# A change to a kernel

A Trainium2 kernel in raw Bass. Each change is traced through the code before it is run; then its result is given, and at the end why.

## The inputs

From the reference program:

~~~python
D_MODEL = 1024
BATCH = 1
SEQ = 512
DEPTH = 1
D_A = 512
HEAD_DIM_A = 128
N_HEADS_A = D_A // HEAD_DIM_A
CHUNK_A = 64
N_HEADS_B = 8
HEAD_DIM_B = 64
D_B = N_HEADS_B * HEAD_DIM_B
IDX_HEADS = 8
IDX_DIM = 64
TOPK_MAX = 256
Q_BLOCK = 128
N_BUCKETS = 32
MAX_DISTANCE = 128
ALPHA = (2 * DEPTH) ** 0.25
BETA = (8 * DEPTH) ** -0.25
LN_EPS = 1e-5
RMS_EPS = 1e-6
SPLITS = [D_A, D_A, D_A, D_A, D_B, D_B, D_B, D_B, IDX_HEADS * IDX_DIM, IDX_DIM, IDX_HEADS, D_MODEL, D_MODEL]
N_IN = sum(SPLITS)
kernel_name = "hgrn2_dsa_gated_hybrid_deepnorm"
_drawn_inputs = setup_inputs
def setup_inputs(seed: int = 0) -> dict:
    key = jax.random.key(seed)
    ks = jax.random.split(key, 12)
    f32 = jnp.float32
    x = jax.random.normal(ks[0], (BATCH, SEQ, D_MODEL), f32)
    w_in = jax.random.normal(ks[1], (DEPTH, D_MODEL, N_IN), f32) * D_MODEL ** -0.5
    b_in = jax.random.normal(ks[2], (DEPTH, N_IN), f32) * 0.02
    w_up_a = jax.random.normal(ks[3], (DEPTH, D_A, D_MODEL), f32) * (D_A ** -0.5) * BETA
    w_up_b = jax.random.normal(ks[4], (DEPTH, D_B, D_MODEL), f32) * (D_B ** -0.5) * BETA
    w_out = jax.random.normal(ks[5], (DEPTH, D_MODEL, D_MODEL), f32) * (D_MODEL ** -0.5) * BETA
    lb_logits = jax.random.normal(ks[6], (DEPTH, D_A), f32) * 0.5
    norm_a_g = 1.0 + 0.02 * jax.random.normal(ks[7], (DEPTH, D_A), f32)
    rel_bias = jax.random.normal(ks[8], (N_BUCKETS, N_HEADS_B), f32) * 0.5
    ln_g = 1.0 + 0.02 * jax.random.normal(ks[9], (DEPTH, D_MODEL), f32)
    ln_b = 0.02 * jax.random.normal(ks[10], (DEPTH, D_MODEL), f32)
    return {"x": x, "w_in": w_in, "b_in": b_in, "w_up_a": w_up_a, "w_up_b": w_up_b, "w_out": w_out,
            "lb_logits": lb_logits, "norm_a_g": norm_a_g, "rel_bias": rel_bias, "ln_g": ln_g, "ln_b": ln_b}
def setup_inputs(seed=0):
    import zlib
    import numpy as np
    out = dict(_drawn_inputs(seed))
    spreads = {}
    factors = {'b_in': 8.0,
     'w_up_b': 2.876,
     'norm_a_g': 8.0,
     'rel_bias': 8.0,
     'ln_g': 2.845,
     'ln_b': 2.92}
    for name, (base, spread) in spreads.items():
        noise = np.random.default_rng([zlib.crc32(name.encode()), seed]).standard_normal(out[name].shape)
        drawn = base * np.exp(spread * noise) if base else spread * noise
        out[name] = __import__('jax').numpy.asarray(drawn.astype(out[name].dtype))
    for name, factor in factors.items():
        out[name] = (out[name] * factor).astype(out[name].dtype)
    return out
~~~

## The kernel

This version passes the check below. Parts that the changes do not touch are left out, as marked.

~~~python
from contextlib import ExitStack
import numpy as np
import concourse.bass as bass
from concourse import mybir
F32 = mybir.dt.float32
F32R = mybir.dt.float32r
I32 = mybir.dt.int32
ALU = mybir.AluOpType
ACT = mybir.ActivationFunctionType
P = 128
D_MODEL, SEQ, DEPTH = 1024, 512, 1
D_A = D_B = 512
HEADS_A, HEADS_B, HEADS_I = 4, 8, 8
# ... lines 14 to 17 left out
KT = D_MODEL // P
TB = SEQ // P
UW = 256
# ... lines 21 to 30 left out
         "gb0", "gb1", "up0", "gb2", "up1", "gb3", "up2", "up3"]
NMAIN = len(UNITS)
NOUT = 4
NU = NMAIN + NOUT
COLUMNS = {"qa": 0, "fa": 512, "ia": 1024, "za": 1536, "qb": 2048, "kb": 2560, "vb": 3072, "zb": 3584,
           "qi": 4096, "ki": 4608, "wi": 4672, "ga": 4680, "gb": 5704}
WKI = 64 + HEADS_I
NPROJ = [sum(n != "kiwi" and not n.startswith("up") for n in UNITS[:u]) for u in range(NMAIN + 1)]
DOTS = [(b, h) for b in range(1, TB) for h in range(HEADS_I)]
ITEMS = [(b, 4 * g + h) for g in range(2) for b in range(TB) for h in range(4)]
GROUPS = [(g, b) for g in range(2) for b in range(TB)]
QK0 = len(DOTS)
TREE0 = QK0 + len(ITEMS)
N_CONSTS = 6
T5W = 3 * P
TREE = [("diag", 0), ("lv", 0), ("lv", 1), ("lv", 2), ("128", 0),
        ("lv", 3), ("256", 0), ("lv", 4), ("256", 1), ("lv", 5), ("lv", 6)]
NTREE = len(TREE)
Q_DOTS = 4 * 3
Q_ITEM = [39 + 2 * (i // 2) if i < 16 else 55 + 4 * ((i - 16) // 2) // 3 for i in range(len(ITEMS))]
Q_GROUP = [Q_ITEM[4 * n + 3] + 4 for n in range(len(GROUPS))]
Q_PREP = (64, 68)
Q_NEAR = (72, 78)
Q_TREE = (73, 82)
TREE_AT = (0, 1, 1, 2, 3, 3, 4, 4, 5, 5, 6)
# ... lines 56 to 61 stand in the diff
FAR_COPIES = [sum(b >= 2 and h % 4 < 2 for b, h in ITEMS[:i + 1]) for i in range(len(ITEMS))]
def topk_rounds():
    plan = {}
    for b, first, per in ((1, 18, 1.8), (2, 27, 1.8), (3, 36, 1.8)):
        for r in range(ROUNDS):
            plan.setdefault(first + int(r / per), []).append((b, r))
    return plan
def hybrid_kernel(nc, x_t, x_tok, w_units, w_kiwi, b_cols, b_ia, b_vb, lb_cols, g_cols, rel_bias,
                  ln_g, ln_b, one_hot, ident, causal, tree_masks, out):
    with ExitStack() as ctx:
        def sb(name, shape, dt=F32, stack=ctx):
            return stack.enter_context(nc.sbuf_tensor(name, shape, dt))
        def sem(name):
            return ctx.enter_context(nc.semaphore(name))
        sb("align", [P, (ALIGNED - DMA_SCRATCH - CONST_BYTES) // 4])
        x_hi, x_lo = (sb(n, [P, KT, SEQ], F32R) for n in ("x_hi", "x_lo"))
        w_raw = sb("w_raw", [P, 2, KT * UW])
        w_hi, w_lo = (sb(n, [P, 2, KT, UW], F32R) for n in ("w_hi", "w_lo"))
        z_a = sb("z_a", [P, HEADS_A, SEQ])
        z_b = sb("z_b", [P, HEADS_B // 2, SEQ])
        U1 = 78 * 1024 + 512
        with ExitStack() as s:
            k_hi2, k_lo2 = sb("k_hi2", [P, SEQ], F32R, s), sb("k_lo2", [P, SEQ], F32R, s)
            with ExitStack() as s2:
                q_hl = sb("q_hl", [P, HEADS_I, SEQ], F32R, s2)
# ... lines 87 to 91 left out
            with ExitStack() as s2:
                kiwi_raw = sb("kiwi_raw", [P, KT, WKI], stack=s2)
                kiwi_hi, kiwi_lo = (sb(n, [P, KT, WKI], F32R, s2) for n in ("kiwi_hi", "kiwi_lo"))
# ... lines 95 to 116 left out
        with ExitStack() as s:
            o_hi, o_lo = (sb(n, [P, 8, SEQ], F32R, s) for n in ("o_hi", "o_lo"))
            m_hi, m_lo = (sb(n, [P, KT, SEQ], F32R, s) for n in ("m_hi", "m_lo"))
            g_b = sb("g_b", [P, 4, SEQ], stack=s)
            mix = sb("mix", [P, 2, SEQ], stack=s)
        with ExitStack() as s:
            y_sb = sb("y_sb", [P, TB, D_MODEL], stack=s)
        sb("over", [P, U1 // 4])
        with ExitStack() as s:
            v_a = sb("v_a", [P, TB, D_A], stack=s)
            gate_a = sb("gate_a", [P, KT, SEQ], stack=s)
        with ExitStack() as s:
            hot_sb, table = sb("hot_sb", [BUCKETS, T5W], stack=s), sb("table", [HEADS_B, T5W], stack=s)
            rel_sb = sb("rel_sb", [BUCKETS, HEADS_B], stack=s)
            sb("under", [P, 2048 - 2 * T5W - HEADS_B], stack=s)
            x_raw = sb("x_raw", [P, KT, SEQ], stack=s)
        with ExitStack() as s:
            ln_gb = sb("ln_gb", [P, 2, D_MODEL], stack=s)
            x_res = sb("x_res", [P, TB, D_MODEL], stack=s)
        sb("over_2", [P, 6 * 1024])
        k_c = sb("k_c", [P, 2, 2 * SEQ])
        id_sb = sb("id_sb", [P, P])
        causal_sb = sb("causal_sb", [P, P])
        ones_sb = sb("ones_sb", [P, P])
        masks_sb = sb("masks_sb", [P, (len(LEVELS) - 2) * 16 + 32], I32)
        att_d = sb("att_d", [P, 2, TB, 32])
        bias = sb("bias", [P, 2 * NMAIN])
        bias_q = sb("bias_q", [P, 2 * NMAIN])
        bias_ia, bias_vb = sb("bias_ia", [P, D_A]), sb("bias_vb", [P, D_B])
        w_idx = sb("w_idx", [P, TB, HEADS_I])
        lb = sb("lb", [P, 7, HEADS_A])
        g_a = sb("g_a", [P, HEADS_A])
        eps = sb("eps", [P, 2])
# ... lines 150 to 161 stand in the diff
        first_in = [sem(f"first_in{j}") for j in range(KT // 2)]
        early_in = sem("early_in")
        kiwi_hi_done, kiwi_lo_done, first_hi_done, first_lo_done = (
            sem(n) for n in ("kiwi_hi_done", "kiwi_lo_done", "first_hi_done", "first_lo_done"))
        k_hi_done, q_hi_done, wi_done, kiwi_out, k_twice = (
            sem(n) for n in ("k_hi_done", "q_hi_done", "wi_done", "kiwi_out", "k_twice"))
        kiwi_in, wi_turned = sem("kiwi_in"), sem("wi_turned")
        consts_in, table_in, row_out, t5_in = sem("consts_in"), sem("table_in"), sem("row_out"), sem("t5_in")
        t5_done, logit_far = sem("t5_done"), sem("logit_far")
        ln_in = sem("ln_in")
        res_in = [sem(f"res_in{t}") for t in range(TB)]
        y_out = sem("y_out")
        table_full, table_done = sem("table_full"), sem("table_done")
        pool_set, bias_q_done = sem("pool_set"), sem("bias_q_done")
        lb_step, lb_exp, lb_log, dve_step = (sem(n) for n in ("lb_step", "lb_exp", "lb_log", "dve_step"))
        x_hi_done, x_lo_done = sem("x_hi_done"), sem("x_lo_done")
        hi_done, lo_done, lo_dve = sem("hi_done"), sem("lo_done"), sem("lo_dve")
        part_done = sem("part_done")
        proj_out = [sem(f"proj_out{j}") for j in range(2)]
        log_full, log_out = sem("log_full"), [sem(f"log_out{j}") for j in range(2)]
        turn_full, turn_out = sem("turn_full"), [sem(f"turn_out{j}") for j in range(2)]
        pv_done, recur_done = sem("pv_done"), sem("recur_done")
        out_out = [sem(f"out_out{j}") for j in range(2)]
        up_out = [sem(f"up_out{j}") for j in range(4)]
        w_idx_done, relu_used, pen_done = sem("w_idx_done"), sem("relu_used"), sem("pen_done")
        logit_pre, exp_done, rcp_done, norm_done = (sem(n) for n in ("logit_pre", "exp_done", "rcp_done", "norm_done"))
        z_sig, gate_a_done = sem("z_sig"), sem("gate_a_done")
        f_dve, f_act, cum_done, k_done = (sem(n) for n in ("forget_dve", "forget_act", "cum_done", "k_done"))
        seg_decay, rl_done, near_done = sem("seg_decay"), sem("rl_done"), sem("near_done")
        reset_set, far_done = sem("reset_set"), sem("far_done")
        dist_end, dist_done = sem("dist_end"), sem("dist_done")
        att_zero, att_done = sem("att_zero"), sem("att_done")
        fac_done, qk_done = sem("fac_done"), sem("qk_done")
        sq_done, rms_done, branch_a = (sem(n) for n in ("sq_done", "rms_done", "branch_a"))
        o_hi_done, o_lo_done = sem("o_hi_done"), sem("o_lo_done")
        mix_done, m_hi_done, m_lo_done = (sem(n) for n in ("mix_done", "m_hi_done", "m_lo_done"))
# ... lines 198 to 203 stand in the diff
            return kiwi_raw if u == 0 else w_raw[:, u % 2, :].rearrange("p (k n) -> p k n", k=KT)
        def split_target(u, kiwi, over_x, ring):
            if u == 0:
                return kiwi
            if NMAIN <= u < NMAIN + 2:
                c = (u - NMAIN) * UW
                return over_x[:, :, c:c + UW]
            return ring[:, u % 2, :, :]
        def wait_split_target(eng, u):
            gb3, up2, up3 = (UNITS.index(n) for n in ("gb3", "up2", "up3"))
            last = {NMAIN: gb3, NMAIN + 1: gb3, NMAIN + 2: up2, NMAIN + 3: up3}.get(u, u - 2)
            if last >= 1:
                eng.wait_ge(part_done, parts(last, 1))
        def parts(u, i):
            return 2 * u + i if u else 1
        def wait_lo(eng, u, n):
            if u < 2:
                eng.wait_ge((kiwi_lo_done, first_lo_done)[u], n)
            elif u in LO_DVE:
                eng.wait_ge(lo_dve, 4 * LO_DVE.index(u) + n)
            else:
                eng.wait_ge(lo_done, 4 * (u - 2 - sum(d < u for d in LO_DVE)) + n)
        def wait_hi(eng, u, j):
            if u == 0:
# ... lines 228 to 247 left out
        def rows(h):
            return slice(64 * (h % 2), 64 * (h % 2) + 64)
        def queries(b):
            return slice(b * P, b * P + P)
# ... lines 252 to 274 left out
        def merged_at(q):
            part = part_out_at(q)
            return part[1] if part and part[0] == "up" else None
# ... lines 278 to 284 left out
        def _(sp):
            def load_half(u, a):
                c = slice(a * KT // 2 * UW, (a + 1) * KT // 2 * UW)
                sp.dma_start(w_raw[:, u % 2, c], w_units[u - 1][:, c]).then_inc(w_in[u % 2][a], 16)
            for k in range(KT):
                sp.dma_start(x_raw[:, k, :], x_t[:, k, :]).then_inc(x_in[k], 16)
                if k in FIRST_BEHIND:
                    j = FIRST_BEHIND.index(k)
                    c = slice(2 * j * UW, 2 * j * UW + 2 * UW)
                    sp.dma_start(w_raw[:, 1, c], w_units[0][:, c]).then_inc(first_in[j], 16)
            for u in range(2, NU):
                if u >= 3:
                    wait_lo(sp, u - 2, 4)
                for a in range(2):
                    load_half(u, a)
                if u == 3:
                    sp.wait_ge(table_done, 1)
                    sp.dma_start(t5_row, table[:]).then_inc(row_out, 16)
                if u == 5:
                    sp.wait_ge(row_out, 16)
                    slid = bass.AP(t5_row.tensor, t5_row.offset, [[1, P], [T5W, HEADS_B], [1, 2 * P]])
                    sp.dma_start(t5_turned[:], slid).then_inc(t5_in, 16)
            sp.wait_ge(recur_done, HEADS_A)
            sp.dma_start(ln_gb[:, 0, :], ln_g.partition_broadcast(P)).then_inc(ln_in, 16)
            sp.dma_start(ln_gb[:, 1, :], ln_b.partition_broadcast(P)).then_inc(ln_in, 16)
            sp.wait_ge(mix_done, KT)
# ... lines 311 to 321 stand in the diff
                nc.tensor.matmul(dst, a_hi, b_hi, start=first, stop=False)
                nc.tensor.matmul(dst, a_hi, b_lo, start=False, stop=False)
                return nc.tensor.matmul(dst, a_lo, b_hi, start=False, stop=last)
            def wait_piece(u, k):
                if k % 2 == 0:
                    wait_lo(pe, u, k // 2 + 1)
            def wait_bank(u, i):
                if NPROJ[u]:
                    pe.wait_ge(proj_out[i], NPROJ[u])
            def quarter_f(u, i, j):
                if j == 0:
                    wait_bank(u, i)
                c = slice(i * P, i * P + P)
                for k in range(4 * j, 4 * j + 4):
                    if i == 0:
                        wait_piece(u, k)
                    mm = split_product(proj_bank[i][:], w_hi[:, u % 2, k, c], w_lo[:, u % 2, k, c],
                                       x_hi[:, k, :], x_lo[:, k, :], k == 0, k == KT - 1)
                if j == 1:
                    mm.then_inc(part_done, 1)
            def opening():
                def kiwi(k):
                    dst, first, last = kiwi_bank[0:WKI, :], k == 0, k == KT - 1
                    wait_piece(0, k)
                    pe.wait_ge(x_hi_done, k + 1)
# ... lines 347 to 350 left out
                def first_qi(i, k):
                    wait_piece(1, k)
                    c = slice(i * P, i * P + P)
                    return split_product(proj_bank[i][:], w_hi[:, 1, k, c], w_lo[:, 1, k, c],
                                         x_hi[:, k, :], x_lo[:, k, :], k == 0, k == KT - 1)
                for k in range(KT // 2):
# ... lines 357 to 359 left out
                for k in range(KT // 2, KT):
                    done = kiwi(k)
                    if k < KT - 1:
                        first_qi(0, k)
                done.then_inc(part_done, 1)
                first_qi(0, KT - 1).then_inc(part_done, 1)
                for k in range(KT // 2, KT):
                    done = first_qi(1, k)
                done.then_inc(part_done, 1)
            def quarter_t(u, i, j):
                if j == 0:
                    wait_bank(u, i)
                tk = queries(2 * i + j)
                for k in range(KT):
                    if i == 0 and j == 0:
                        wait_piece(u, k)
                    mm = split_product(proj_bank[i][:, j * UW:(j + 1) * UW], x_hi[:, k, tk], x_lo[:, k, tk],
                                       w_hi[:, u % 2, k, :], w_lo[:, u % 2, k, :], k == 0, k == KT - 1)
                if j == 1:
                    mm.then_inc(part_done, 1)
            def turn_wi():
                pe.wait_ge(wi_done, 1)
                pe.wait_ge(early_in, 32)
                for t in range(TB):
                    mm = nc.tensor.transpose(turn_bank[0][:, t * HEADS_I:(t + 1) * HEADS_I], wi_t[:, queries(t)],
                                             id_sb[64:WKI, 64:WKI])
                mm.then_inc(wi_turned, 1)
            def quarter_up(u, i, j):
# ... lines 388 to 396 left out
                c = slice(i * P, i * P + P)
                for k in range(4 * j, 4 * j + 4):
                    if i == 0:
                        wait_piece(u, k)
                    mm = split_product(up_bank[fill % 4][:], w_hi[:, u % 2, k, c], w_lo[:, u % 2, k, c],
                                       o_hi[:, k, :], o_lo[:, k, :], k % 4 == 0, k % 4 == 3)
                if j == 1:
                    mm.then_inc(part_done, 1)
# ... lines 405 to 408 left out
            def dots(i):
# ... lines 410 to 417 left out
                nc.tensor.matmul(dst[:, 0:n], q_hl[:, h, queries(b)], k_hi2[:, 0:n], start=True, stop=False)
                nc.tensor.matmul(dst[:, 0:n], q_hl[:, h, queries(b)], k_lo2[:, 0:n],
                                 start=False, stop=True).then_inc(log_full, 1)
            def scores(i):
# ... lines 422 to 427 left out
                nc.tensor.matmul(dst[:, 0:n], q_b[rows(h), h // 2, queries(b)], k_b[rows(h), h // 2, 0:n],
                                 start=True, stop=True).then_inc(log_full, 1)
            def turn_probs(i):
# ... lines 431 to 434 left out
                for c in range(b + 1):
                    mm = nc.tensor.transpose(turn_bank[i % 2][:, queries(c)], prob[:, i % 4, queries(c)], id_sb[:])
                mm.then_inc(turn_full, 1)
            def attend(i):
# ... lines 439 to 447 left out
                for c in range(b + 1):
                    for e in range(2):
                        mm = nc.tensor.matmul(out_bank[n % 2][rows(e), queries(h % 4 // 2)],
                                              v_b[:, c, (h + e) * 64:(h + e) * 64 + 64],
                                              prob_t[:, (i + e) % 4, queries(c)], start=(c == 0), stop=(c == b),
                                              skip_group_check=True)
                        if c == b:
                            mm.then_inc(pv_done, 1)
            def tree(p, n):
# ... lines 457 to 459 left out
                if kind == "diag":
# ... lines 461 to 463 left out
                    for a in range(2):
                        for t in range(TB):
                            c = (a * TB + t) * 32
                            for i in range(0, P, 32):
                                block = slice(t * P + i, t * P + i + 32)
                                mm = nc.tensor.matmul(dst[i:i + 32, c:c + 32], k_a[:, 2 * p + a, block],
                                                      q_a[:, 2 * p + a, block], start=True, stop=True)
                elif kind == "lv":
# ... lines 472 to 475 left out
                    for a in range(2):
                        for t in range(TB):
# ... lines 478 to 490 left out
                            for keys, later, row, col in parts:
                                mm = nc.tensor.matmul(dst[row:row + keys.shape[-1], c + col:c + col + later.shape[-1]],
                                                      keys, later, start=True, stop=True)
                elif kind == "128":
                    pe.wait_ge(far_done, 6 * p + 4)
                    for a in range(2):
                        for t in range(2):
                            mm = nc.tensor.matmul(dst[:, queries(2 * a + t)], far[:, 0, a, queries(t)],
                                                  far[:, 1, a, queries(t)], start=True, stop=True)
                else:
                    pe.wait_ge(far_done, 6 * p + 6)
                    for t in range(2):
                        mm = nc.tensor.matmul(dst[:, t * 256:t * 256 + 256], far[:, 2, m, queries(t)],
                                              far[:, 3, m, :], start=True, stop=True)
                mm.then_inc(log_full, 1)
            def recur(h):
                bank = out_bank[h % 2]
# ... lines 508 to 513 left out
                for s in range(TB):
                    mm = nc.tensor.matmul(bank[:, s * P:SEQ], v_a[:, s, queries(h)], att[:, h % 2, s, s * P:SEQ],
                                          start=(s == 0), stop=(s == TB - 1), skip_group_check=True)
                mm.then_inc(recur_done, 1)
# ... lines 518 to 546 left out
                                 stop=True).then_inc(table_full, 1)
            pe.wait_ge(pool_set, 1)
            for n in range(WARM):
                nc.tensor.matmul(turn_bank[1][:, 0:P], ones_sb[:], ones_sb[:], start=True, stop=True)
            opening()
            for u, name in list(enumerate(UNITS))[2:]:
                for q in range(4):
                    i, j = q // 2, q % 2
                    if name.startswith("up"):
                        quarter_up(u, i, j)
                    elif name[:2] in ("vb", "ia"):
                        quarter_t(u, i, j)
                    else:
                        quarter_f(u, i, j)
                    if (u, q) == (2, 1):
                        t5_table()
                        pe.wait_ge(pool_set, 1)
                    side(4 * u + q)
            for half in range(2):
                wait_lo(pe, NMAIN + 2 * half + 1, 4)
                for t in range(TB):
                    bank = y_bank[half][t]
                    if half == 0 and t < 2:
                        pe.wait_ge(out_out[t], len(GROUPS) // 2 + 2)
                    elif half == 0:
# ... lines 572 to 577 stand in the diff
                        m = m_hi[:, k, queries(t)], m_lo[:, k, queries(t)]
                        if half == 0:
                            mm = split_product(bank[:], *m, x_hi[:, k, :], x_lo[:, k, :], k == 0, k == KT - 1)
                        else:
# ... lines 582 to 587 stand in the diff
                nc.scalar.activation(split_target(u, kiwi_hi, x_hi, w_hi)[:, k, :], raw(u)[:, k, :],
                                     ACT.Copy).then_inc(done, 1)
            def split_first(j):
                act.wait_ge(first_in[j], 16)
                round_tiles(1, slice(2 * j, 2 * j + 2), first_hi_done)
            def split_hi(u, a):
                act.wait_ge(w_in[u % 2][a], 16 * (u // 2))
                if a == 0:
                    wait_split_target(act, u)
                round_tiles(u, slice(4 * a, 4 * a + 4), hi_done)
            def round_x(k):
                act.wait_ge(x_in[k], 16)
                nc.scalar.activation(x_hi[:, k, :], x_raw[:, k, :], ACT.Copy).then_inc(x_hi_done, 1)
            def leave_bank(u, i):
                name = UNITS[u]
                kind = name[:2]
                if kind in ("vb", "ia", "up") or (name == "kiwi" and i == 1):
                    return
                act.wait_ge(part_done, parts(u, i))
                tile = 0 if name == "kiwi" else 2 * int(name[2]) + i
                c = 2 * u + i
                func, b_col, scale = ACT.Identity, bias[:, c:c + 1], 1.0
                if kind == "ki":
                    nc.scalar.activation(k_hi2[0:64, :], kiwi_bank[0:64, :], ACT.Identity,
                                         bias=bias[0:64, c:c + 1]).then_inc(k_hi_done, 1)
# ... lines 613 to 625 left out
                elif kind in ("zb", "za"):
                    n = 2 * (u - UNITS.index("zb0")) + i
                    if n == 0:
                        act.wait_ge(x_lo_done, KT)
# ... lines 630 to 669 left out
            def forget(p, n):
# ... lines 671 to 683 left out
                elif n == 3:
                    act.wait_ge(lb_log, 1)
                    for a in range(2):
                        c = slice(a * SEQ, a * SEQ + SEQ)
# ... lines 688 to 715 left out
            def tree_copy(p, n):
# ... lines 717 to 721 left out
                bank = log_bank[idx % 2]
# ... lines 723 to 726 left out
                if kind == "lv":
                    h = LEVELS[m]
                    for row, col in ((0, 0),) if m == 0 else ((0, 0), (64, 32)):
                        keys = slice(row, row + h)
                        src = bank[keys, :].rearrange("p (a t n) -> p a t n", a=2, t=TB)[:, :, :, col:col + h]
                        base = att[keys, 0, 0, row + h:row + 2 * h]
                        ins = nc.scalar.activation(strided(base, [[TB * SEQ, 2], [SEQ + P, TB], [1, h]]), src, ACT.Copy)
                elif kind == "128":
                    for a in range(2):
                        ins = nc.scalar.activation(
                            strided(att[:, a, 0, P:2 * P], [[2 * (SEQ + P), 2], [1, P]]),
                            bank[:, 2 * a * P:2 * a * P + 2 * P].rearrange("p (t n) -> p t n", t=2), ACT.Copy)
                else:
                    ins = nc.scalar.activation(att[:, m, 0:2, 2 * P:SEQ],
                                               bank[:].rearrange("p (t n) -> p t n", t=2), ACT.Copy)
# ... lines 742 to 764 left out
            def round_merged(m):
                act.wait_ge(mix_done, m + 1)
                nc.scalar.activation(m_hi[:, m, :], mix[:, m % 2, :], ACT.Copy).then_inc(m_hi_done, 1)
# ... lines 768 to 806 left out
            round_tiles(0, slice(0, 4), kiwi_hi_done)
            for k in range(KT):
# ... lines 809 to 811 left out
                if k == 2:
                    round_tiles(0, slice(4, 8), kiwi_hi_done)
# ... lines 814 to 857 left out
            round_merged(KT - 1)
# ... lines 859 to 861 left out
            for t in range(TB):
                act.wait_ge(y_aggr, t + 1)
                nc.scalar.activation(rstd[:, t, 0:1], aggr[:, t, 1:2], ACT.Ln, bias=eps[:, 1:2]).then_inc(ln_log, 1)
                act.wait_ge(ln_log, t + 1)
                nc.scalar.activation(rstd[:, t, 1:2], rstd[:, t, 0:1], ACT.Exp, scale=-0.5).then_inc(ln_rstd, 1)
        @block.vector
        def _(dve):
            steps = [0]
            def link(ins):
                steps[0] += 1
                ins.then_inc(dve_step, 1)
                dve.wait_ge(dve_step, steps[0])
# ... lines 874 to 877 left out
            def lower_bound():
# ... lines 879 to 882 left out
                nc.vector.tensor_tensor(lb[:, 4, :], lb[:, 2, :], lb[:, 3, :], ALU.mult).then_inc(lb_step, 1)
# ... lines 884 to 890 left out
            def leave_bank(u, i):
                name = UNITS[u]
                kind = name[:2]
                if name == "kiwi" and i == 0:
                    dve.wait_ge(k_hi_done, 1)
                    dve.wait_ge(wi_done, 1)
                    nc.vector.scalar_tensor_tensor(out=k_lo2[0:64, :], in0=kiwi_bank[0:64, :],
                                                   scalar=bias[0:64, 2 * u:2 * u + 1], in1=k_hi2[0:64, :].bitcast(F32),
                                                   op0=ALU.add, op1=ALU.subtract).then_inc(kiwi_out, 1)
# ... lines 900 to 902 left out
                elif kind == "qi":
                    c = 2 * u + i
                    for h in (4 * int(name[2]) + 2 * i, 4 * int(name[2]) + 2 * i + 1):
                        dve.wait_ge(q_hi_done, h + 1)
                        ins = nc.vector.scalar_tensor_tensor(
                            out=q_hl[rows(h + 1), h, :], in0=proj_bank[i][rows(h), :], scalar=bias[rows(h), c:c + 1],
                            in1=q_hl[rows(h), h, :].bitcast(F32), op0=ALU.add, op1=ALU.subtract)
                    ins.then_inc(proj_out[i], 1)
                elif kind in ("vb", "ia"):
                    n = int(name[2])
                    c = slice(n * UW, n * UW + UW)
# ... lines 914 to 916 left out
                    row = (bias_vb if kind == "vb" else bias_ia)[:, c].unsqueeze(1).broadcast_to([P, 2, UW])
                    nc.vector.tensor_tensor((v_b if kind == "vb" else v_a)[:, 2 * i:2 * i + 2, c],
                                            proj_bank[i][:].rearrange("p (t n) -> p t n", t=2), row,
                                            ALU.add).then_inc(proj_out[i], 1)
                elif kind in ("zb", "za"):
                    n = 2 * (u - UNITS.index("zb0")) + i
                    dve.wait_ge(z_sig, n + 1)
                    nc.vector.scalar_tensor_tensor(out=z_part(n), in0=proj_bank[i][:],
                                                   scalar=bias[:, 2 * u + i:2 * u + i + 1], in1=gate_a[:, n, :],
                                                   op0=ALU.add, op1=ALU.mult).then_inc(proj_out[i], 1)
            def scale_w():
                dve.wait_ge(wi_turned, 1)
                nc.vector.tensor_scalar(
                    w_idx[:], turn_bank[0][:, 0:TB * HEADS_I].rearrange("p (t h) -> p t h", t=TB),
                    WSCALE, None, ALU.mult).then_inc(w_idx_done, 1)
            def add_score(i):
# ... lines 933 to 939 left out
                if h == 0:
                    ins = nc.vector.tensor_scalar(score[b][:], relus[:, i % 2, 0:n], w, None, ALU.mult)
                else:
                    dve.wait_ge(relu_used, i)
                    ins = nc.vector.scalar_tensor_tensor(out=score[b][:], in0=relus[:, i % 2, 0:n], scalar=w,
                                                         in1=score[b][:], op0=ALU.mult, op1=ALU.add)
                ins.then_inc(relu_used, 1)
                if h == HEADS_I - 1:
                    dve.wait_ge(relu_used, i + 1)
                    diag = score[b][:, b * P:b * P + P]
                    link(nc.vector.tensor_tensor(diag, diag, causal_sb[:], ALU.add))
            def topk_round(b, r):
                link(nc.vector.max(best8[:], score[b][:]))
                link(nc.vector.match_replace(score[b][:], best8[:], score[b][:], TAKEN))
                if r == ROUNDS - 1:
                    nc.vector.tensor_scalar(pen[b][:], score[b][:], TAKEN, NEG, ALU.not_equal,
                                            ALU.mult).then_inc(pen_done, 1)
# ... lines 957 to 963 left out
            def logits(i):
# ... lines 965 to 972 left out
                nc.vector.tensor_tensor_reduce(out=prob[:, i % 4, 0:n], in0=log_bank[i % 2][:, 0:n],
                                               in1=logit[:, i % 2, 0:n], scale=-1.0, scalar=3e38,
                                               op0=ALU.add, op1=ALU.min,
                                               accum_out=nmax[:, i % 4:i % 4 + 1]).then_inc(log_out[i % 2], 1)
            def invert_sums(i):
# ... lines 978 to 980 left out
                pair = slice(i % 4, i % 4 + 2)
                nc.vector.reciprocal(prob_rcp[:, pair], prob_sum[:, pair]).then_inc(rcp_done, 1)
            def gate_group(n):
# ... lines 984 to 989 left out
                z = z_b[:, 2 * g:2 * g + 2, queries(b)]
                nc.vector.tensor_tensor(z, out_bank[n % 2][:, 0:2 * P].rearrange("p (c t) -> p c t", c=2), z,
                                        ALU.mult).then_inc(out_out[n % 2], 1)
            def forget(p, n):
# ... lines 994 to 996 left out
                if n == 0:
# ... lines 998 to 1001 left out
                    nc.vector.scalar_tensor_tensor(out=d[:, 0, :], in0=f, scalar=-1.0, in1=f, op0=ALU.mult,
# ... lines 1003 to 1010 left out
                else:
                    dve.wait_ge(f_dve, 4 * p + 4)
                    dve.wait_ge(f_act, 5 * p + 5)
                    link(nc.vector.tensor_tensor(log_sig, log_sig, d[:, 1, :], ALU.add))
                    dve.wait_ge(reset_set, 3)
                    for a in range(2):
                        nc.vector.tensor_tensor_scan(cum[:, 2 * p + a, :], reset[:], log_sig[:, a * SEQ:a * SEQ + SEQ],
                                                     0.0, ALU.mult, ALU.add).then_inc(cum_done, 1)
            def near_products(p):
# ... lines 1020 to 1023 left out
                nc.vector.tensor_tensor(q_r[:], q_r[:], q_a[:, 2 * p:2 * p + 2, :], ALU.mult).then_inc(near_done, 1)
                nc.vector.tensor_tensor(k_l[:], k_l[:], k_a[:, 2 * p:2 * p + 2, :], ALU.mult).then_inc(near_done, 1)
            def far_factors(p):
                dve.wait_ge(seg_decay, 5 * (p + 1))
                for dst, x, y in ((far_f[:, 2, :, 1:2], far_f[:, 2, :, 2:3], far_g[:, :, 2:3]),
# ... lines 1029 to 1031 left out
                    link(nc.vector.tensor_tensor(dst, x, y, ALU.mult))
            def far_products_128(p):
# ... lines 1034 to 1036 left out
                for kind, (src, quad0) in enumerate(((k_l, 0), (q_r, 2))):
                    for a in range(2):
                        s4 = src[:, a, :].rearrange("p (b s t) -> p b s t", b=2, t=SEG)[:, :, quad0:quad0 + 2, :]
                        f4 = far_f[:, kind, a, :].rearrange("p (b s) -> p b s", b=2)
                        nc.vector.tensor_tensor(far[:, kind, a, :].rearrange("p (b s t) -> p b s t", b=2, t=SEG), s4,
                                                f4.unsqueeze(3).broadcast_to([P, 2, 2, SEG]),
                                                ALU.mult).then_inc(far_done, 1)
            def far_products_256(p):
                for kind, (src, half) in enumerate(((k_l, 0), (q_r, 256)), 2):
                    s4 = src[:, :, half:half + 256].rearrange("p a (s t) -> p a s t", t=SEG)
                    nc.vector.tensor_tensor(far[:, kind, :, :].rearrange("p a (s t) -> p a s t", t=SEG), s4,
                                            far_f[:, kind, :, :].unsqueeze(3).broadcast_to([P, 2, 4, SEG]),
                                            ALU.mult).then_inc(far_done, 1)
# ... lines 1050 to 1062 left out
            def level_products(p, lv):
# ... lines 1064 to 1073 left out
                nc.vector.tensor_tensor(flat(q_c[:, ring]).rearrange("p (n t) -> p n t", t=h), v[:, :, h:2 * h],
                                        q[:, :, h:2 * h], ALU.mult).then_inc(qk_done, 1)
                nc.vector.tensor_tensor(groups(k_c[:, ring, :], h)[:, :, 0:h], v[:, :, 0:h], k[:, :, 0:h],
                                        ALU.mult).then_inc(qk_done, 1)
            def tree_place(p, n):
# ... lines 1079 to 1082 left out
                bank = log_bank[idx % 2]
                dve.wait_ge(log_full, idx + 1)
                if kind == "diag":
# ... lines 1086 to 1090 left out
                    nc.vector.copy_predicated(att_d[:].rearrange("p a t n -> p (a t) n"), mask,
                                              strided(bank[:], [[32, 2 * TB], [1, 32]])).then_inc(log_out[idx % 2], 1)
# ... lines 1093 to 1096 left out
                src = strided(bank[:], [[16, 2 * TB], [h, 16 // h], [1, h]])
                mask = strided(masks_sb[:, 16 * (m - 2):], [[0, 2 * TB], [h, 16 // h], [1, h]])
                nc.vector.copy_predicated(later_halves(h), mask, src).then_inc(log_out[idx % 2], 1)
            def gate_branch_a(h):
# ... lines 1101 to 1105 left out
                nc.vector.tensor_tensor(root, out_bank[h % 2][:], root, ALU.mult).then_inc(out_out[h % 2], 1)
                dve.wait_ge(out_out[h % 2], len(GROUPS) // 2 + h // 2 + 1)
                nc.vector.scalar_tensor_tensor(out=z_a[:, h, :], in0=root, scalar=g_a[:, h:h + 1], in1=z_a[:, h, :],
                                               op0=ALU.mult, op1=ALU.mult).then_inc(branch_a, 1)
            def split_lo(u, j):
                wait_hi(dve, u, j)
                k = slice(2 * j, 2 * j + 2)
                done = (kiwi_lo_done, first_lo_done)[u] if u < 2 else lo_dve
                nc.vector.tensor_tensor(split_target(u, kiwi_lo, x_lo, w_lo)[:, k, :], raw(u)[:, k, :],
                                        split_target(u, kiwi_hi, x_hi, w_hi)[:, k, :].bitcast(F32),
                                        ALU.subtract).then_inc(done, 1)
            def split_branches(j):
                z = z_a if j < 2 else z_b
                dve.wait_ge(branch_a, HEADS_A)
                dve.wait_ge(o_hi_done, j + 1)
                nc.vector.tensor_tensor(flat(o_lo[:, 2 * j:2 * j + 2, :]), flat(z[:, 2 * j % 4:2 * j % 4 + 2, :]),
                                        flat(o_hi[:, 2 * j:2 * j + 2, :]).bitcast(F32),
                                        ALU.subtract).then_inc(o_lo_done, 1)
            def merge(m):
                u = UNITS.index(f"up{m // 2}")
                dve.wait_ge(part_done, parts(u, m % 2))
                dve.wait_ge(gate_a_done, m // 2 + 1)
                wait_proj_out(dve, f"gb{m // 2}", m % 2)
                if m >= 2:
                    dve.wait_ge(m_hi_done, m - 1)
                    dve.wait_ge(m_lo_done, m - 1)
                fa, fb = 2 * m % 4, (2 * m + 1) % 4
                mx, gb = mix[:, m % 2, :], g_b[:, m % 4, :]
                nc.vector.tensor_tensor(mx, up_bank[fa][:], gate_a[:, m, :], ALU.mult).then_inc(up_out[fa], 1)
                nc.vector.tensor_tensor(gb, up_bank[fb][:], gb, ALU.mult).then_inc(up_out[fb], 1)
                dve.wait_ge(up_out[fa], m // 2 + 1)
                dve.wait_ge(up_out[fb], m // 2 + 1)
                nc.vector.tensor_tensor(mx, mx, gb, ALU.add).then_inc(mix_done, 1)
# ... lines 1139 to 1151 stand in the diff
                    leave_bank(u - 1, 1)
                if j == 2 and u >= 1:
                    leave_bank(u, 0)
                if q == 7:
                    leave_bank(0, 0)
                for i in range(2 * (q - Q_DOTS), 2 * (q - Q_DOTS) + 2):
                    if 0 <= i < len(DOTS):
                        add_score(i)
                for i in items_at(q - 2):
                    move_probs(i)
                for n in groups_at(q):
                    gate_group(n)
                for i in items_at(q):
                    logits(i)
                for b, r in rounds.get(q, ()):
                    topk_round(b, r)
                for i in items_at(q)[::2]:
                    invert_sums(i)
                if u and u + 1 in LO_DVE:
                    for piece in ((), (0,), (1, 2), (3,))[j]:
                        split_lo(u + 1, piece)
                for p in range(2):
                    if q in (Q_PREP[p], Q_PREP[p] + 1, Q_PREP[p] + 2):
                        forget(p, q - Q_PREP[p])
                    if q == Q_NEAR[p] - (2, 1)[p]:
# ... lines 1177 to 1201 left out
                for h in range(HEADS_A):
                    if q == Q_TREE[h // 2] + 9:
                        gate_branch_a(h)
                if Q_MERGE <= q < Q_MERGE + 4:
                    split_branches(q - Q_MERGE)
                m = merged_at(q)
                if m is not None:
                    merge(m)
            for j in range(KT // 2):
                split_lo(0, j)
                split_x(2 * j)
                split_lo(1, j)
                split_x(2 * j + 1)
            dve.wait_ge(early_in, 32)
            nc.vector.tensor_scalar(bias_q[:], bias[:], QSCALE, None, ALU.mult).then_inc(bias_q_done, 1)
            for q in range(4 * NMAIN):
                side(q)
                if q == Q_ITEM[0] - 3:
                    lower_bound()
                if q == 8:
                    scale_w()
                if q == 10:
                    dve.wait_ge(table_full, 1)
                    nc.vector.tensor_copy(table[:], turn_bank[0][0:HEADS_B, 0:T5W]).then_inc(table_done, 1)
# ... lines 1226 to 1247 stand in the diff
        @block.gpsimd
        def _(pool):
            nc.gpsimd.memset(ones_sb[:], 1.0 / P)
            nc.gpsimd.memset(eps[:, 0:1], RMS_EPS)
            nc.gpsimd.memset(eps[:, 1:2], LN_EPS).then_inc(pool_set, 1)
            def split_lo(u, j):
                wait_hi(pool, u, j)
                k = slice(2 * j, 2 * j + 2)
                nc.gpsimd.tensor_tensor(split_target(u, kiwi_lo, x_lo, w_lo)[:, k, :], raw(u)[:, k, :],
                                        split_target(u, kiwi_hi, x_hi, w_hi)[:, k, :].bitcast(F32),
                                        ALU.subtract).then_inc(lo_done, 1)
            def bias_and_penalty(i):
                b, h = ITEMS[i]
                if i == 0:
                    pool.wait_ge(consts_in, 16 * N_CONSTS)
                if h % 4 == 0:
                    pool.wait_ge(t5_done, h // 4 + 1)
                if h == 0 and b:
                    pool.wait_ge(pen_done, b)
                if i >= 2:
                    wait_log_out(pool, QK0 + i - 2)
                n = (b + 1) * P
                if b >= 2 and h % 4 < 2:
                    nc.gpsimd.tensor_copy(logit[:, i % 2, 0:n - 2 * P], pen[b][:, 0:n - 2 * P]).then_inc(logit_far, 1)
                band = min(n, 2 * P)
                nc.gpsimd.tensor_tensor(logit[:, i % 2, n - band:n], t5[:, h, 2 * P - band:],
                                        pen[b][:, n - band:] if b else causal_sb[:], ALU.add).then_inc(logit_pre, 1)
# ... lines 1275 to 1322 left out
def kernel(**inputs):
# ... lines 1324 to 1327 left out
    def unit(rows_by_tile):
        return rows_by_tile.reshape(KT, P, -1).transpose(1, 0, 2).reshape(P, -1)
    units, b_cols = [], np.zeros((P, 2 * NMAIN), np.float32)
    for u, name in enumerate(UNITS):
# ... lines 1332 to 1336 left out
        elif kind == "up":
            c = slice(int(name[2]) * UW, int(name[2]) * UW + UW)
            units.append(unit(np.concatenate([a["w_up_a"][0][:, c], a["w_up_b"][0][:, c]], 0)))
        else:
            c = COLUMNS[kind] + int(name[2]) * UW
            units.append(unit(w_in[:, c:c + UW]))
            b_cols[:, 2 * u], b_cols[:, 2 * u + 1] = b_in[c:c + P], b_in[c + P:c + UW]
    for n in (0, 1, 3, 2):
        units.append(unit(a["w_out"][0][:, n * UW:n * UW + UW]))
    arrays = {
        "x_t": x.reshape(SEQ, KT, P).transpose(2, 1, 0), "x_tok": x.reshape(TB, P, D_MODEL),
# ... lines 1348 to 1359 left out
    out = nc.dram_tensor("out_0", (TB, P, D_MODEL), F32, kind="ExternalOutput").ap()
    hybrid_kernel(nc, *args, out)
    r = run_bass_kernel_spmd(nc, [{f"in_{k}": v for k, v in arrays.items()}], core_ids=[0])
    return r.results[0]["out_0"].reshape(1, SEQ, D_MODEL)
~~~

## The check

Each version is built for the chip and then run in the instruction-level simulator with its race detector on. The run must end, and the outputs must be finite and agree with the reference within bounds. A version can fail by a data race, a semaphore race, a deadlock, NaN or inf, wrong values, a read of memory that it has not written, or a refusal by the build. The simulator fills memory that was never written with NaN and refuses most reads of bytes that still belong to an earlier tile.

## Change 1, to the kernel above

~~~diff
--- before.py
+++ after.py
@@ -56,6 +56,8 @@
 Q_MERGE = Q_TREE[1] + 10
 LO_DVE = tuple(range(Q_PREP[0] // 4 + 1, Q_MERGE // 4 + 2))
 ROUNDS = TOPK // 8
+HALVES = [slice(c, c + 512) for c in (0, 512)]
+QUARTERS = [slice(c, c + UW) for c in range(0, D_MODEL, UW)]
 FIRST_BEHIND = (0, 2, 4, 6)
 WARM = 10
 DMA_SCRATCH, CONST_BYTES, ALIGNED = 4096, 128, 6144
@@ -150,12 +152,14 @@
         best8 = sb("best8", [P, 8])
         nmax = sb("nmax", [P, 4])
         prob_sum, prob_rcp = sb("prob_sum", [P, 4]), sb("prob_rcp", [P, 4])
-        stats, aggr, rstd = sb("stats", [P, TB, 2, 6]), sb("aggr", [P, TB, 2]), sb("rstd", [P, TB, 2])
+        stats_last = sb("stats_last", [P, 4, 6])
+        stats, aggr, rstd = sb("stats", [P, TB - 1, 2, 6]), sb("aggr", [P, TB, 2]), sb("rstd", [P, TB, 2])
         ps = [ctx.enter_context(nc.psum_tensor(f"bank{i}", [P, 512], F32)) for i in range(8)]
         proj_bank, log_bank, turn_bank, out_bank = ps[0:2], ps[2:4], ps[4:6], ps[6:8]
         kiwi_bank = out_bank[0]
         up_bank = log_bank + turn_bank
         y_bank = [out_bank + proj_bank, log_bank + turn_bank]
+        last_bank = y_bank[1][TB - 1], y_bank[0][0]
         t5_row = nc.dram_tensor("t5_row", [HEADS_B, T5W], F32).ap()
         x_in = [sem(f"x_in{k}") for k in range(KT)]
         w_in = [[sem(f"w_in{j}_{a}") for a in range(2)] for j in range(2)]
@@ -198,6 +202,8 @@
         y_full, y_aggr = sem("y_full"), sem("y_aggr")
         ln_log, ln_rstd, y_done = sem("ln_log"), sem("ln_rstd"), sem("y_done")
         rounds = topk_rounds()
+        def out_pieces(t):
+            return HALVES if t < TB - 1 else HALVES[:1] + QUARTERS[2:]
         def unit_width(u):
             return WKI if u < NMAIN and UNITS[u] == "kiwi" else UW
         def raw(u):
@@ -311,11 +317,10 @@
             for t in range(TB):
                 sp.dma_start(x_res[:, t, :], x_tok[t]).then_inc(res_in[t], 16)
             for t in range(TB):
-                for half in range(2):
-                    c = slice(half * 512, half * 512 + 512)
-                    sp.wait_ge(y_done, 2 * t + half + 1)
+                for n, c in enumerate(out_pieces(t)):
+                    sp.wait_ge(y_done, 2 * t + n + 1)
                     sp.dma_start(out[t][:, c], y_sb[:, t, c]).then_inc(y_out, 16)
-            sp.wait_ge(y_out, 16 * 2 * TB)
+            sp.wait_ge(y_out, 16 * (2 * TB + 1))
         @block.tensor
         def _(pe):
             def split_product(dst, a_hi, a_lo, b_hi, b_lo, first, last):
@@ -572,6 +577,8 @@
                         pe.wait_ge(proj_out[t - 2], NPROJ[NMAIN])
                     else:
                         pe.wait_ge(up_out[t], 2 * KT // 4)
+                    if half == 1 and t == TB - 1:
+                        break
                     for k in range(KT):
                         if half == 0 and t == 0:
                             pe.wait_ge(m_lo_done, k + 1)
@@ -582,6 +589,13 @@
                             mm = split_product(bank[:].rearrange("p (s n) -> p s n", s=2), *m,
                                                w_hi[:, :, k, :], w_lo[:, :, k, :], k == 0, k == KT - 1)
                     mm.then_inc(y_full, 1)
+            pe.wait_ge(y_aggr, 1)
+            for part in range(2):
+                for k in range(KT):
+                    mm = split_product(last_bank[part][:, 0:UW], m_hi[:, k, queries(TB - 1)],
+                                       m_lo[:, k, queries(TB - 1)], w_hi[:, part, k, :], w_lo[:, part, k, :],
+                                       k == 0, k == KT - 1)
+                mm.then_inc(y_full, 1)
         @block.scalar
         def _(act):
             def round_tiles(u, k, done):
@@ -1139,13 +1153,26 @@
                 dve.wait_ge(m_hi_done, m + 1)
                 nc.vector.tensor_tensor(m_lo[:, m, :], mx, m_hi[:, m, :].bitcast(F32),
                                         ALU.subtract).then_inc(m_lo_done, 1)
-            def residual(t, half):
-                c = slice(half * 512, half * 512 + 512)
-                dve.wait_ge(y_full, TB * half + t + 1)
+            def residual(t, bank, c, full):
+                dve.wait_ge(y_full, full)
                 dve.wait_ge(res_in[t], 16)
                 link(nc.vector.scalar_tensor_tensor(out=y_sb[:, t, c], in0=x_res[:, t, c], scalar=ALPHA,
-                                                    in1=y_bank[half][t][:], op0=ALU.mult, op1=ALU.add))
+                                                    in1=bank[:, 0:c.stop - c.start], op0=ALU.mult, op1=ALU.add))
+            def row_stats(t, half):
+                c = HALVES[half]
+                residual(t, y_bank[half][t], c, TB * half + t + 1)
                 link(nc.vector.bn_stats(stats[:, t, half, :], y_sb[:, t, c]))
+            def last_stats(n):
+                link(nc.vector.bn_stats(stats_last[:, n, :], y_sb[:, TB - 1, QUARTERS[n]]))
+            def last_row_stats(half):
+                if half == 0:
+                    residual(TB - 1, y_bank[0][TB - 1], HALVES[0], TB)
+                    last_stats(0)
+                    last_stats(1)
+                else:
+                    for n in (2, 3):
+                        residual(TB - 1, last_bank[n - 2], QUARTERS[n], 2 * TB + n - 2)
+                        last_stats(n)
             def side(q):
                 u, j = q // 4, q % 4
                 if j == 0 and u >= 1:
@@ -1226,22 +1253,27 @@
                 if q in (Q_ITEM[0] - 8, Q_ITEM[0] - 6):
                     turn_t5(0 if q == Q_ITEM[0] - 8 else 4)
             merge(KT - 1)
+            for t in range(TB - 1):
+                row_stats(t, 0)
+            last_row_stats(0)
             for t in range(TB):
-                residual(t, 0)
-            for t in range(TB):
-                residual(t, 1)
+                if t < TB - 1:
+                    row_stats(t, 1)
+                    groups_of_row = stats[:, t, :, :]
+                else:
+                    last_row_stats(1)
+                    groups_of_row = stats_last[:]
                 if t == 0:
                     dve.wait_ge(ln_in, 32)
-                nc.vector.bn_aggr(aggr[:, t, :], stats[:, t, :, :].rearrange("p a b -> p (a b)")).then_inc(y_aggr, 1)
+                nc.vector.bn_aggr(aggr[:, t, :], groups_of_row.rearrange("p a b -> p (a b)")).then_inc(y_aggr, 1)
                 dve.wait_ge(y_aggr, t + 1)
-                halves = slice(0, 512), slice(512, 1024)
-                for c in halves:
+                for c in HALVES:
                     y = y_sb[:, t, c]
                     centred = nc.vector.scalar_tensor_tensor(out=y, in0=y, scalar=aggr[:, t, 0:1], in1=ln_gb[:, 0, c],
                                                              op0=ALU.subtract, op1=ALU.mult)
                 link(centred)
                 dve.wait_ge(ln_rstd, t + 1)
-                for c in halves:
+                for c in out_pieces(t):
                     y = y_sb[:, t, c]
                     nc.vector.scalar_tensor_tensor(out=y, in0=y, scalar=rstd[:, t, 1:2], in1=ln_gb[:, 1, c],
                                                    op0=ALU.mult, op1=ALU.add).then_inc(y_done, 1)
~~~

### Trace

1. The hunks in order:
- `HALVES` holds two slices of 512 columns; `QUARTERS` holds four of 256.
- SBUF: `stats_last` [P,4,6] is new and `stats` shrinks to TB-1 rows.
- `last_bank` names `y_bank[1][3]` and `y_bank[0][0]`.
- `out_pieces(t)` gives two pieces for rows 0 to 2 and three for row 3.
- SP: waits on `y_done` and the final `y_out` total follow the pieces.
- PE: a `break` at half 1, t 3, then a wait on `y_aggr` and two 256-column products with `y_full` increments.
- DVE: `residual` is parameterised; `row_stats`, `last_stats` and `last_row_stats` are new; the final loop is rewritten.

2. Space. `stats` was 48 floats, 192 bytes. It is now 36 floats, 144 bytes, and `stats_last` adds 96. Growth is 48 bytes, 64 if sizes round to 32. The total in bytes: base `ALIGNED` 6144; x pair 32768, w_raw 16384, w pair 32768, z_a and z_b 16384, giving 98304; U1 80384; `over_2` 24576; `k_c` 8192; the three square constants 1536. That is 212992 above the base. With seven levels (the `TREE` list reaches `("lv", 6)`), masks take 448, att_d 1024, the two biases 512 rounded, bias_ia and bias_vb 4096, w_idx 128, lb 128, and g_a, eps, best8, nmax, prob_sum, prob_rcp 32 each, making 6528. Stats, aggr and rstd add 96+160+32+32 = 320. The sum is 225984 against 224 KiB = 229376 in the Trainium skill's SBUF page, so 3392 bytes remain with the kernel's own 4096-byte scratch figure inside the base. It fits.

3. Banks. `ps[6:8]` is `out_bank` and `ps[0:2]` is `proj_bank`, so `y_bank[0]` is banks 6,7,0,1 and `y_bank[1]` is 2,3,4,5. `last_bank` is bank 5 and bank 6. Is bank 5 free before part 0? In half 1, t 3 the else branch runs `pe.wait_ge(up_out[t], 2 * KT // 4)`, that is up_out[3] >= 4, and only then the `break`. `merge` increments up_out[3] as `fb` for m = 1,3,5,7, four times. The wait survives the break, so bank 5 has been drained.

4. Is bank 6 free before part 1? It holds row 0, half 0, from y_full = 1. Its reader is `residual(0, y_bank[0][0], HALVES[0], 1)`, which sits inside `link`, so DVE waits for its completion. `bn_aggr` for row 0 issues later and raises y_aggr to 1 on completion. PE executes `pe.wait_ge(y_aggr, 1)` before both parts. Both the write-after-read and the bank-collision question close on that wait. The start=True of part 1 clears written bits across bank 6, but no group is open there and columns 256 to 511 are not read again.

5. Can the new PE wait close a cycle? DVE needs y_full 1,2,3 for `row_stats(t, 0)`, 4 for `last_row_stats(0)`, and 5 for `row_stats(0, 1)`. PE has issued increments 1 to 7 before its y_aggr wait. DVE also needs ln_in >= 32 and res_in, which come from SP. SP waits for recur_done and mix_done there, both earlier than this tail, and only afterwards for y_done. No edge leads from the first `bn_aggr` back to y_full 8 or 9. No cycle.

6. y_full counts. Half 0 gives 1..4; half 1 for t 0,1,2 gives 5,6,7; the parts give 8 and 9. Waits: `TB * half + t + 1` is 1,2,3 then 5,6,7; the last row waits for `TB` = 4, then `2 * TB + n - 2` = 8 for n 2 and 9 for n 3. Every increment is a PE matmul; the skill's TensorE page says matmuls complete in program order. All match.

7. Which columns does each slot hold? Output units are packed in order n = 0,1,3,2. UNITS has kiwi, two units each of qi, qa, fa, ia, za, qb, kb, vb and zb (18), and four each of ga, gb and up (12): 31. Thus NMAIN is odd, unit 33 (n=3) sits in slot 1 and unit 34 (n=2) in slot 0. Part 0 reads slot 0, columns 512 to 767, which is QUARTERS[2]; part 1 reads slot 1, QUARTERS[3]. `last_bank[n - 2]` pairs them correctly. The swapped packing order was the suspicious spot, and parity resolves it. `wait_lo(pe, NMAIN + 3, 4)` was already taken at the start of half 1, and its Pool count covers unit 33 too. Nothing loads the ring after unit 34.

8. Operands. The product is [128,128] stationary by 256 moving, output 256 fp32 columns in one bank, the same width that `quarter_t` uses. DVE `residual` has one PSUM input, `bank[:, 0:256]`, and one SBUF input of 256 columns for a quarter; for a half the widths are 512 and 512. Legal.

9. Statistics. Row 3: `last_stats(0)` and `(1)` read columns 0 to 511 after the linked residual; n = 2 and 3 each follow their own linked residual. All four slots of `stats_last` are written before `bn_aggr` reads them, 24 values, four groups of equal size 256. Rows 0 to 2 write both halves of `stats[:, t]`, with t at most 2, inside the shape. Every `bn_stats` is linked, so the skill's same-engine read-after-write warning is met. No unwritten read.

10. The centring loop uses `HALVES` for all rows and links the second instruction as before. DVE is strict FIFO by the skill, and the following pass also waits for ln_rstd. The final pass uses the pieces: row 3 covers 0..511, 512..767, 768..1023, all inside centred data. `y_done` reaches 2,4,6 then 9. SP waits for `2 * t + n + 1`: 7,8,9 on row 3, each matched to its own piece. DMAs issued number 6 + 3 = 9, and the end waits for 16*9 = `16 * (2 * TB + 1)`. Closed exactly.

11. Overlays. `y_sb` is 16 KiB from the start of its region, exactly under `o_hi`. The late PE work reads `m_hi` and `m_lo`, which begin after both o tensors at 32 KiB, so DVE writes to `y_sb` during the new products touch neither. ACT lines 859 to 861 are left out; its printed waits on y_aggr keep counts 1..4.

12. Weighing. The riskiest new access is the PE write into bank 6 while DVE works through the tail; `pe.wait_ge(y_aggr, 1)` behind the linked residual of row 0 closes it. Slot parity, y_full, y_done and y_out totals all agree, and space holds. The forecast is that the version ends cleanly with correct values.

Verdict before the run: it passes the check (chance of passing: 94 in 100).

### Result

The version passed the check. It also gave the right result on a Trainium2 chip.

## Why change 1 passed

A near version failed with a data race:

~~~text
PsumBankConflict: PSUM bank conflict (core 0): DVE READ(bank5) and the earlier PE WRITE(bank5) both use PSUM bank 5, partitions 0-31, and nothing orders them: the earlier instruction is PE instruction #2595 and engine DVE is only synchronized with PE instructions through #2571.
Prior Instruction I-3272 :  PE Matmult out=[dt.float32@bank5_set+256:[[512, 128], [1, 256]]] in=[dt.float32r@w_hi_set+3840:[[4096, 128], [1, 256]], dt.float32r@m_lo_set+3968:[[4096, 128], [1, 128]]] start_tensor_calc=False stop_tensor_calc=True tile_size=(128, 128) tile_position=(0, 0)  update:S[y_full]++1
[cut]
~~~

From that version to this one:

~~~diff
--- before.py
+++ after.py
@@ -160,4 +160,5 @@
         up_bank = log_bank + turn_bank
         y_bank = [out_bank + proj_bank, log_bank + turn_bank]
+        last_bank = y_bank[1][TB - 1], y_bank[0][0]
         t5_row = nc.dram_tensor("t5_row", [HEADS_B, T5W], F32).ap()
         x_in = [sem(f"x_in{k}") for k in range(KT)]
@@ -589,7 +590,8 @@
                                                w_hi[:, :, k, :], w_lo[:, :, k, :], k == 0, k == KT - 1)
                     mm.then_inc(y_full, 1)
+            pe.wait_ge(y_aggr, 1)
             for part in range(2):
                 for k in range(KT):
-                    mm = split_product(y_bank[1][TB - 1][:, part * UW:part * UW + UW], m_hi[:, k, queries(TB - 1)],
+                    mm = split_product(last_bank[part][:, 0:UW], m_hi[:, k, queries(TB - 1)],
                                        m_lo[:, k, queries(TB - 1)], w_hi[:, part, k, :], w_lo[:, part, k, :],
                                        k == 0, k == KT - 1)
@@ -1152,13 +1154,12 @@
                 nc.vector.tensor_tensor(m_lo[:, m, :], mx, m_hi[:, m, :].bitcast(F32),
                                         ALU.subtract).then_inc(m_lo_done, 1)
-            def residual(t, half, c, full):
+            def residual(t, bank, c, full):
                 dve.wait_ge(y_full, full)
                 dve.wait_ge(res_in[t], 16)
                 link(nc.vector.scalar_tensor_tensor(out=y_sb[:, t, c], in0=x_res[:, t, c], scalar=ALPHA,
-                                                    in1=y_bank[half][t][:, c.start - half * 512:c.stop - half * 512],
-                                                    op0=ALU.mult, op1=ALU.add))
+                                                    in1=bank[:, 0:c.stop - c.start], op0=ALU.mult, op1=ALU.add))
             def row_stats(t, half):
                 c = HALVES[half]
-                residual(t, half, c, TB * half + t + 1)
+                residual(t, y_bank[half][t], c, TB * half + t + 1)
                 link(nc.vector.bn_stats(stats[:, t, half, :], y_sb[:, t, c]))
             def last_stats(n):
@@ -1166,10 +1167,10 @@
             def last_row_stats(half):
                 if half == 0:
-                    residual(TB - 1, 0, HALVES[0], TB)
+                    residual(TB - 1, y_bank[0][TB - 1], HALVES[0], TB)
                     last_stats(0)
                     last_stats(1)
                 else:
                     for n in (2, 3):
-                        residual(TB - 1, 1, QUARTERS[n], 2 * TB + n - 2)
+                        residual(TB - 1, last_bank[n - 2], QUARTERS[n], 2 * TB + n - 2)
                         last_stats(n)
             def side(q):
~~~

The riskiest spot is row 3's last half, now made as two quarters so that DVE reads one while PE computes the other. The near version put both in `y_bank[1][TB - 1]`, bank 5, at `part * UW`. DVE's `residual` for quarter 2 waits only for `y_full` 8, while PE goes on with quarter 3.

The message names that overlap. PE #2595 writes `bank5_set+256`, reads slot 1 of `w_hi` (3840 = 2048 + 7·256) and raises `y_full`; DVE is synchronized only through #2571. The gap of 24 is KT = 8 times three matmuls, exactly part 1. Disjoint columns do not help: the Trainium skill's PSUM page says that two engines on one bank and quadrant collide whatever the address, and the checker enforces this.

Here `last_bank = y_bank[1][TB - 1], y_bank[0][0]` puts quarter 3 in bank 6, so DVE's read of bank 5 meets no PE write. Reusing bank 6 is safe because `pe.wait_ge(y_aggr, 1)` follows row 0's `bn_aggr`, which DVE issues after the linked `residual` that read bank 6. PE has by then issued `y_full` 1 to 7, and `bn_aggr` needs only 5, so no cycle forms. Bank 5's older reader is covered by `up_out[3]` at 4, a wait that stands before the `break`.

The trace in hindsight. The forecast was right. Steps 3 and 4 decided it: they place the parts in banks 5 and 6, and order bank 6's reuse through `y_aggr` and the linked read. The trace did not spell out that bank 5 must stay free of PE writes while DVE reads quarter 2, though its separate banks give this. Step 2 inferred the level count and took scratch as the kernel's 4096 bytes, where the skill's SBUF page reserves 16 KiB; the accepted build settles the space doubt. Step 7 rebuilt the partly left-out `UNITS` as 31 names, so n = 3 is in slot 1 and n = 2 in slot 0; the correct values agree. Step 11 left ACT's omitted lines open, and the pass found no fault there.

To carry over. When one PSUM result is cut into pieces so that VectorE drains one while TensorE computes the next, check that the pieces lie in different banks, not just different columns, and that a wait orders the borrowed bank's last reader before its new write.
